# A change to a kernel

A Trainium2 kernel in Tile. Each change is traced through the code before it is run; then its result is given, and at the end why.

## The inputs

From the reference program:

~~~python
D_MODEL = 1024
BATCH = 1
SEQ = 1024
DEPTH = 1
CTX_LEN = 256
GRID_W = 64
CHUNK = 128
ROWS_PER_CHUNK = CHUNK // GRID_W
MIX_W = D_MODEL
S5_W = D_MODEL // 4
GM_W = MIX_W - S5_W
GM_HEAD_DIM = 128
GM_HEADS = GM_W // GM_HEAD_DIM
S5_GROUP = 16
S5_GROUPS = S5_W // S5_GROUP
S5_STATE = 64
IN_COLS = S5_W + 2 * GM_W
N_EXPERTS = 16
CAPACITY_FACTOR = 2
D_FF = 2816
ALPHA = (2.0 * DEPTH) ** 0.25
BETA = (8.0 * DEPTH) ** -0.25
LN_EPS = 1e-6
kernel_name = 'hybrid_gmlp_s5_ecmoe_prefix_dit_block'
_first_inputs = setup_inputs
_narrow_inputs = setup_inputs
~~~

The reference program's inputs, by name, type and shape:

~~~text
x: float32 [1, 1024, 1024]
c: float32 [1, 1024]
ctx: float32 [1, 256, 1024]
c_ctx: float32 [1024]
w_ada: float32 [1, 1024, 6144]
b_ada: float32 [1, 6144]
w_in: float32 [1, 1024, 1792]
gm_ws: float32 [1, 6, 128, 128]
gm_bs: float32 [1, 6, 128]
s5_a_re: float32 [1, 2, 16, 64]
s5_a_im: float32 [1, 2, 16, 64]
s5_log_step: float32 [1, 2, 16]
s5_b_re: float32 [1, 2, 16, 64, 16]
s5_b_im: float32 [1, 2, 16, 64, 16]
s5_c_re: float32 [1, 2, 16, 16, 64]
s5_c_im: float32 [1, 2, 16, 16, 64]
s5_d: float32 [1, 16, 16]
s5_w_glu: float32 [1, 256, 256]
s5_b_glu: float32 [1, 256]
w_out: float32 [1, 1024, 1024]
ln1_g: float32 [1, 1024]
ln1_b: float32 [1, 1024]
w_router: float32 [1, 1024, 16]
moe_w_gate: float32 [1, 16, 1024, 2816]
moe_w_up: float32 [1, 16, 1024, 2816]
moe_w_down: float32 [1, 16, 2816, 1024]
ln2_g: float32 [1, 1024]
ln2_b: float32 [1, 1024]
~~~

## The kernel

This version passes the check below. Parts that the changes do not touch are left out, as marked.

~~~python
import collections
import itertools
import math
from contextlib import ExitStack
import concourse.bass as bass
import concourse.tile as tile
from concourse import mybir
from concourse._compat import with_exitstack
F32 = mybir.dt.float32
F32R = mybir.dt.float32r
BF = mybir.dt.bfloat16
I32 = mybir.dt.int32
AF = mybir.ActivationFunctionType
OP = mybir.AluOpType
PSUM = bass.MemoryType.PSUM
D = 1024
SEQ = 1024
NT = SEQ // 128
E = 16
DFF = 2816
ALPHA = 2.0 ** 0.25
LN_EPS = 1e-6
MAGIC = 12582912.0
PI = math.pi
PPE = 33
# ... lines 26 to 28 left out
AHEAD = 3
NH = 4
NR = 1
FREE = 0, 4, 0, 2, 0, 0, 1, 1
FREE2 = 1
LASTMM = (0, 0), (0, 1), (1, 0), (1, 1), (2, 0), (3, 0), (2, 1), (3, 1)
STEPS = 3
WAIT = 20
LATE = 519, 520
YAT = 7
YSUM = 4
FINAL = 525
BYDVE = 0, 1
SPREAD = 22
WHOLE = 0, 2, 4, 6, 10, 12, 16, 18, 525, 526, 527
SMALL = [("ident", 128), ("combo", 130), ("before", 128), ("cc", 16), ("b_ada", 48), ("gm_bs", 6), ("b_glu", 2),
         ("w_router", 128), ("dcol", 8), ("id2", 16), ("tidx", 8), ("pidx", 1), ("slots", 128)]
LAG = 1, 2, 3, 4
HOLD = 0
EARLY = 2
HDVE = (1,)
def bc(ap, shape):
    return ap.to_broadcast(shape)
class S5:
    def __init__(self, nc, pool, psum, psum_tr, ident, id2, dcol):
        self.nc, self.ps, self.ptr = nc, psum, psum_tr
        self.ident, self.id2, self.dcol = ident, id2, dcol
        self.half = [pool, pool]
    def more(self, pool):
        self.half[1] = pool
    def t(self, name, *shape, tag=None, q=0):
        return self.half[q % 2].tile([128, *shape], F32, name=name, tag=tag or name)
# ... lines 61 to 74 left out
    def cmul(self, o, a, b, t):
        v = self.nc.vector
        v.tensor_tensor(t[0], a[0], b[0], OP.mult)
        v.tensor_tensor(t[1], a[1], b[1], OP.mult)
        v.tensor_tensor(t[2], a[0], b[1], OP.mult)
        v.tensor_tensor(t[3], a[1], b[0], OP.mult)
        v.tensor_tensor(o[0], t[0], t[1], OP.subtract)
        v.tensor_tensor(o[1], t[2], t[3], OP.add)
    def powers(self, out, base, n, t, sq):
# ... lines 84 to 87 left out
        v.tensor_copy(out[1][:, :, 1:2], base[1])
        k, i, cur = 2, 0, base
        while k < n:
            nxt = (sq[0][:, :, i:i + 1], sq[1][:, :, i:i + 1])
            self.cmul(nxt, cur, cur, [x[:, :, 0:1] for x in t])
            m = min(k, n - k)
            self.cmul([o[:, :, k:k + m] for o in out], [o[:, :, 0:m] for o in out],
# ... lines 95 to 98 left out
    def flip(self, out, src, n, order):
        for c in range(2):
            o = out[c].rearrange("p (q d r) k -> p q d r k", q=4, d=2)
            s = src[c].rearrange("p (q d r) k -> p q d r k", q=4, d=2)
            for d in range(2):
                x = s[:, :, d, :, 0:n]
                self.nc.vector.tensor_copy(o[:, :, d], x if order[d] > 0 else x[:, :, :, ::-1])
    def load(self, src):
        self.par = self.t("par", 4, 160, tag="z0").rearrange("p a b -> p (a b)")
        self.nc.sync.dma_start(self.par[:, 0:560], src[:, 0:560])
    def load_c(self, src):
        self.pc = self.t("pc", 2, 256).rearrange("p a b -> p (a b)")
        self.nc.sync.dma_start(self.pc, src[:, 560:1072])
# ... lines 112 to 207 left out
    def tmps(self, *shape):
        n = math.prod(shape)
        x = [self.t(f"tmp{i}", 320)[:, 0:n] for i in range(2)]
        if len(shape) == 3:
            return [y.rearrange("p (a b c) -> p a b c", a=shape[0], b=shape[1]) for y in x]
        return [y.rearrange("p (a b) -> p a b", a=shape[0]) for y in x]
    def cmul2(self, o, a, b, conj=False):
        v = self.nc.vector
        for c in range(0, o[0].shape[1], 2):
# ... lines 217 to 227 left out
    def lift_b(self, q):
        c = slice(4 * q, 4 * q + 4)
        sh = [128, 4, 8, 16]
        self.bl = [self.t(f"bl{i}", 4, 8, 16, tag=f"bp{i}", q=q) for i in range(2)]
        yield from self.cmul2(self.bl, [bc(x[:, c, :, None], sh) for x in self.pb],
                              [bc(x[:, c, None, :], sh) for x in self.bb])
        for i in range(2):
            for gp in range(2):
                rows = slice(64 * gp, 64 * gp + 64)
                self.nc.vector.tensor_scalar(self.bz[i][rows, :, 16 * gp:16 * gp + 16], self.bb[i][rows, c],
                                             -1.0 if i else 1.0, None, op0=OP.mult)
    def turn_b(self):
        blT = [self.t(f"blT{i}", 4, 128) for i in range(2)]
        for i in range(2):
            ps = self.ptr()
            for k in range(4):
                self.nc.tensor.transpose(ps[:, k * 128:(k + 1) * 128], self.bl[i][:, k].rearrange("p j h -> p (j h)"),
                                         self.ident)
            self.nc.scalar.activation(blT[i].rearrange("p c x -> p (c x)"), ps, AF.Copy)
        return blT
    def lift_c(self, q):
        c = slice(4 * q, 4 * q + 4)
        sh = [128, 4, 9, 16]
        cri = [self.pc[:, 256 * i:256 * i + 256].rearrange("p (c h) -> p c h", h=16) for i in range(2)]
        self.cx = [self.t(f"cx{i}", 4, 9, 16, q=q) for i in range(2)]
        yield from self.cmul2(self.cx, [bc(x[:, c, :, None], sh) for x in self.pa],
                              [bc(x[:, c, None, :], sh) for x in cri])
    def phasors(self, q):
        c = slice(4 * q, 4 * q + 4)
        sh = [128, 4, 10, 16]
        e = [self.t(f"e{i}", 4, 160, q=q) for i in range(2)]
        yield from self.cmul2([x.rearrange("p c (a b) -> p c a b", a=10) for x in e],
                   [bc(x[:, c, :, None], sh) for x in self.ea], [bc(x[:, c, None, :], sh) for x in self.eb])
        return e
# ... lines 262 to 358 left out
def block_kernel(ctx: ExitStack, tc: tile.TileContext, a: dict, out: bass.AP):
    nc = tc.nc
    v, act, pe, pool = nc.vector, nc.scalar, nc.tensor, nc.gpsimd
    dram = ctx.enter_context(tc.tile_pool(name="dram", bufs=1, space=bass.MemoryType.DRAM))
    K = ctx.enter_context(tc.tile_pool(name="consts", bufs=1))
    S_ = ctx.enter_context(tc.tile_pool(name="slots", bufs=1))
    ctx.enter_context(tc.manual_schedule())
    pp = tc.tile_pool(name="psum", bufs=1, space=PSUM)
    banks = {"pool": pp.__enter__(), "mm": 2, "sp": 2, "tr": 2, "ac": 1, "rk": 1}
    def bank(name):
        return banks["pool"].tile([128, 512], F32, name=name, bufs=banks[name])
    def mm():
        return bank("mm")
    def trp():
        return bank("tr")
    def acp():
        return bank("ac")
    turn = itertools.cycle(("ac", "rk"))
    def acp2():
        return bank(next(turn))
    x_d = a["x"].rearrange("(t p) d -> t p d", p=128)
    mix_d = dram.tile([NT, 128, 768], F32, name="mix_d")
    n2_d = dram.tile([SEQ, D], F32, name="n2_d")
    tz_d = dram.tile([4, 32, 512], F32, name="tz_d")
    g_d = dram.tile([2, D], F32, name="g_d")
    acc_d = dram.tile([SEQ, D], F32, name="acc_d")
# ... lines 385 to 387 left out
    for h in range(1, 6):
        for i in range(2):
            if h < 4:
                ada_at[pair] = len(src)
                src += [a["w_ada"][8 + 2 * pair], a["w_ada"][9 + 2 * pair]]
                pair += 1
            if h < 5 and i == 0:
                w_at[h + 1] = len(src)
                src.append(a["w_in"][h + 2])
    wo_at = len(src)
    src += [a["w_out"][i] for i in (1, 2, 3, 0)]
    n_pre = len(src)
    seq = []
    for e in range(E):
        for n in range(6):
            g = 2 if n < 5 else 1
            b = e * PPE + n * 6
            seq += [(e, n, "g", j, b + j) for j in range(g)]
            seq += [(e, n, "u", j, b + g + j) for j in range(g)]
            if n:
                seq += [(e, n - 1, "d", j, b - 2 + j) for j in range(2)]
        seq += [(e, 5, "d", 0, e * PPE + 32)]
    queue = [("w", i) for i in range(len(seq))]
    late = [("l2", 0), ("last", 0)] + [("acc", i) for i in range(NT // 2)]
    for i, item in itertools.zip_longest(LATE, late):
        queue.insert(i or len(queue), item)
    queue = [("gate", i) for i in range(4)] + queue
    load_item = {"w": lambda t, i, eng: eng.dma_start(t, a["w_moe"][seq[i][4]]),
                 "gate": lambda t, i, eng: eng.dma_start(t, a["w_ada"][20 + i])}
    raw = {}
    state = {"next": 0}
    turns = dict.fromkeys(("big", "raw", "wh", "wl"), 0)
    free = collections.deque((S_, f"s{i}") for i in (8, 9, 10, 12))
    held = {}
    def slot(name, kind, shape, dtype=F32):
        first, n = {"big": (0, 8), "raw": (8, 2), "wh": (10, 2), "wl": (12, 2)}[kind]
        i = first + turns[kind] % n
        turns[kind] += 1
        return S_.tile(shape, dtype, name=name, tag=f"s{i}")
    def load_next(eng=nc.sync):
        i = state["next"]
        if i < n_pre:
            raw[i] = slot("raw", "big" if i < 8 else "raw", [128, 2048])
            nc.sync.dma_start(raw[i], src[i])
        elif i < n_pre + len(queue):
            item = queue[i - n_pre]
            held[item] = pl, tag = free.popleft()
            raw[item] = pl.tile([128, 2048], F32, name="raw", tag=tag)
            load_item[item[0]](raw[item], item[1], eng)
        state["next"] = i + 1
    def load_to(n, eng=nc.sync):
        while state["next"] < n_pre + n:
            load_next(eng)
    sp = K.tile([128, a["small"].shape[1]], F32, name="sp")
    nc.sync.dma_start(sp, a["small"])
    off = {}
    o = 0
# ... lines 445 to 447 left out
    ident, combo, before = off["ident"], off["combo"], off["before"]
    bcol = off["b_ada"].rearrange("p (c o) -> p c o", o=1)
    w_r = off["w_router"].rearrange("p (k e) -> p k e", e=E)
    mhalf = K.tile([128, 8], F32, name="mhalf")
    v.memset(mhalf, -0.5)
    def stats(x, st, mv, rstd, w=512):
        for i in range(x.shape[1] // w):
            v.bn_stats(st[:, i], x[:, i * w:(i + 1) * w])
        end_stats(st, mv, rstd)
    def end_stats(st, mv, rstd):
        v.bn_aggr(mv, st)
        pool.tensor_scalar(rstd, mv[:, 1:2], LN_EPS, None, op0=OP.add)
        pool.tensor_tensor(rstd, rstd, mhalf[:, 0:1], OP.pow)
    def open_pool(name, side=None):
        c = tc.tile_pool(name=name, bufs=1, side=side) if side else tc.tile_pool(name=name, bufs=1)
        return c, c.__enter__()
    def close(c):
        c.__exit__(None, None, None)
    def finish_stats(st):
        mv = K.tile([128, 2], F32, name="mv", bufs=3)
        rstd = K.tile([128, 1], F32, name="rstd", bufs=3)
        end_stats(st, mv, rstd)
        return mv, rstd
    def row_stats(x):
        st = K.tile([128, 2, 6], F32, name="st", bufs=3)
        for i in range(2):
            v.bn_stats(st[:, i], x[:, i * 512:(i + 1) * 512])
        return finish_stats(st)
# ... lines 476 to 484 left out
    NI = len(items)
    tok, turned, xm = {}, {}, {}
    def tok_load(i):
        if i >= NI:
            return
        kind, t = items[i]
        xt = X_.tile([128, D], F32, name="xt", bufs=3)
        nc.sync.dma_start(xt, x_d[t] if kind == "x" else a["ctx"][t * 128:(t + 1) * 128])
        tok[i] = [xt, None]
    def tok_stats(i):
        if i < NI:
            tok[i][1] = row_stats(tok[i][0])
    def tok_norm(i):
        if i < NI:
            xt, (mv, rstd) = tok[i]
            v.tensor_scalar(xt, xt, mv[:, 0:1], rstd, op0=OP.subtract, op1=OP.mult)
    def tok_turn(i):
        if i >= NI:
            return
        xt = tok.pop(i)[0]
        turned[i] = []
        for half in range(2):
            p = trp()
            for c in range(4):
                k = 4 * half + c
                pe.transpose(p[:, c * 128:(c + 1) * 128], xt[:, k * 128:(k + 1) * 128], ident)
            turned[i].append(p)
    def take(i):
        kind, t = items[i]
        s = slice(t % 2 * 128, t % 2 * 128 + 128)
        return [x[:, :, s] for x in xm[kind, t // 2]]
    def tok_mod(i):
# ... lines 517 to 523 left out
        for half, p in enumerate(turned.pop(i)):
            t = X_.tile([128, 4, 128], F32, name="xmt", bufs=2)
# ... lines 526 to 532 left out
    def ada_piece(i, p):
        t = raw.pop(i).rearrange("p (k n) -> p k n", k=8)
        for r in range(2):
            for c in range(4):
                k = 2 * c + r
                pe.matmul(p[32 * c:32 * c + 32], s_t[:, k, :], t[:, k, :], start=(r == 0), stop=(r == 1),
                          tile_position=(0, 32 * c))
    def ada_pair(i, j, pl, tag, bufs):
        p = mm()
        ada_piece(i, p[:, 0:256])
        ada_piece(j, p[:, 256:512])
        rows = pl.tile([128, 512], F32, name="arow", tag=tag, bufs=bufs)
        act.activation(rows, p, AF.Copy)
        return rows
    def conv_w(i):
        h = slot("wh", "wh", [128, 8, 256], F32R)
        l = slot("wl", "wl", [128, 8, 256], F32R)
        t = raw[i].rearrange("p (k n) -> p k n", k=8)
        act.activation(h, t, AF.Copy)
        v.tensor_tensor(l, t, h.bitcast(F32), OP.subtract)
        return h, l
    def proj(p, xh, xl, w):
        for k in range(8):
            pe.matmul(p, xh[:, k], w[0][:, k], start=(k == 0), stop=False)
            pe.matmul(p, xh[:, k], w[1][:, k], start=False, stop=False)
            pe.matmul(p, xl[:, k], w[0][:, k], start=False, stop=(k == 7))
    zk = Z_.tile([128, 8, 256], F32, name="zk")
    def z_s5(i):
        kind, t = items[i]
        if kind == "c":
            t += 6
        p = mm()
        proj(p[:, 0:256], *take(i), ws5)
        z = X_.tile([128, 256], F32, name="zs5", bufs=2)
        act.activation(z, p[:, 0:256], AF.Copy)
        pool.dma_start(zk[t * 16:(t + 1) * 16], z)
    def by_group(q, t, s):
        act.activation(t[s], zk.rearrange("p j (g h) -> p g j h", h=16)[s, 4 * q:4 * q + 4, ::-1], AF.Copy)
        return t.rearrange("p g j h -> p g (j h)")
    ctx_done, lat_done = [], []
    ready, driven, built, read = [], [], [], []
    def lifted(q):
        yield from s5.lift_b(q)
        yield from s5.lift_c(q)
        while len(driven) < q:
            yield "pause"
        blT = s5.turn_b()
        e = yield from s5.phasors(q)
        ready.append((e, blT))
        yield from s5.toeplitz(q, act.dma_start, tz_d)
        built.append((s5.T, s5.cx))
    def lift_flow():
# ... lines 585 to 587 left out
        U = A_.tile([128, 16, 160], F32, name="U")
        u.append(U)
        c = slice(96, 128)
        for q2 in range(2):
            zts = [by_group(2 * q2 + q, A_.tile([128, 4, 8, 16], F32, name="zt", tag=f"bp{q}"), c) for q in range(2)]
# ... lines 593 to 605 left out
    def s5_flow():
        while not lat_done or not u:
            yield "pause"
        U = u[0]
        for q2 in range(2):
            zts = [by_group(2 * q2 + q, H_.tile([128, 4, 8, 16], F32, name="zt", bufs=2), slice(0, 128))
# ... lines 612 to 619 left out
        yk = Z_.tile([128, 8, 256], F32, name="yk", tag="zk")
        yield "pause"
        for q in range(4):
# ... lines 623 to 628 left out
            P = s5.P
# ... lines 630 to 639 left out
        G_ = later["G"]
        gT = G_.tile([128, 2, SEQ], F32, name="gT")
        wglu = G_.tile([128, 2, 256], F32, name="wglu")
# ... lines 643 to 655 left out
        halves = [(ch, slice(512 * b, 512 * b + 512), (acp2, trp)[b]()) for b in range(2) for ch in range(2)]
# ... lines 657 to 661 left out
        for ch, s, p in halves:
            sg = G_.tile([128, 512], F32, name="sg", bufs=4)
# ... lines 664 to 675 left out
    flows = [lift_flow(), s5_flow()]
    left = [0.0]
    def pull(n):
        left[0] = min(left[0], 0.0) + n
        for f in flows[::-1]:
            while left[0] > 0:
                y = next(f, "pause")
                if y == "pause":
                    break
                left[0] -= y or 1.0
    for _ in range(8):
# ... lines 687 to 693 left out
    s_t = K.tile([128, 8, 32], F32, name="s_t")
    v.memset(s_t, 0.0)
    act.activation(s_t[:, :, 0:2], off["cc"].rearrange("p (k c) -> p k c", c=2), AF.Silu)
    mod1 = K.tile([128, 16, 2], F32, name="mod1")
    mod2 = K.tile([128, 16], F32, name="mod2")
# ... lines 699 to 706 left out
    ws = W_.tile([128, 6, 128], F32, name="ws")
# ... lines 708 to 722 left out
    def head_a(h, t):
        p = mm()
        proj(p[:, 0:256], *take(t + 2), wc)
        uv = W_.tile([128, 256], F32, name="uv", bufs=LAG[3] + 2)
        act.activation(uv, p[:, 0:256], AF.Gelu_apprx_tanh)
        live[h, t] = [uv]
    def head_s(h, t):
        st = W_.tile([128, 1, 6], F32, name="hst", bufs=3)
        mv = W_.tile([128, 2], F32, name="hmv", bufs=3)
        rstd = W_.tile([128, 1], F32, name="hrstd", bufs=3)
        stats(live[h, t][0][:, 128:256], st, mv, rstd, 128)
        live[h, t] += [mv, rstd]
    def head_n(h, t):
        uv, mv, rstd = live[h, t]
        v.tensor_scalar(uv[:, 128:256], uv[:, 128:256], mv[:, 0:1], rstd, op0=OP.subtract, op1=OP.mult)
    def head_p(h, t):
        p = bank("sp")
        pe.matmul(p[:, 0:128], ws[:, h, :], live[h, t][0][:, 128:256], start=True, stop=True)
        live[h, t].append(p)
    def head_m(h, t):
        uv, _, _, p = live.pop((h, t))
        u = uv[:, 0:128]
        v.scalar_tensor_tensor(u, p[:, 0:128], off["gm_bs"][:, h:h + 1], u, op0=OP.add, op1=OP.mult)
        stored.append((mix_d[t, :, h * 128:(h + 1) * 128], u))
    units = [(h, t) for h in range(6) for t in range(NT)]
    NU = len(units)
    def unit(i):
        if i < NU:
            head_a(*units[i])
        for f, lag in zip((head_s, head_n, head_p), LAG):
            if 0 <= i - lag < NU:
                f(*units[i - lag])
        if stored:
            act.dma_start(*stored.pop(0))
        if 0 <= i - LAG[3] < NU:
            head_m(*units[i - LAG[3]])
    arows = {}
    def ada_a(n):
        arows[n] = ada_pair(ada_at[n], ada_at[n] + 1, H_, "arow", 1)
        load_next()
        load_next()
# ... lines 764 to 779 left out
    halves = [slice(0, 512), slice(512, 1024)]
    wo, wo_slots = {}, []
    def conv_wo(i):
        t = raw[wo_at + i].rearrange("p (k n) -> p k n", k=2)
        wo_slots.append([(S_, f"s{(turns['big'] + n) % 8}") for n in range(2)])
        h, l = [slot(n, "big", [128, 2, D], F32R) for n in ("woH", "woL")]
        act.activation(h, t, AF.Copy)
        v.tensor_tensor(l, t, h.bitcast(F32), OP.subtract)
        k = 2 * ((i + 1) % 4)
        wo[k] = h[:, 0], l[:, 0]
        wo[k + 1] = h[:, 1], l[:, 1]
    loaded = {}
    def b_load(t):
        ml = B_.tile([128, 768], F32, name="ml", bufs=2)
        nc.sync.dma_start(ml, mix_d[t])
        xt = B_.tile([128, D], F32, name="xr", bufs=3)
        nc.sync.dma_start(xt, x_d[t])
        loaded[t] = ml, xt
    mixT = {}
    def b_tr(t):
        ml = loaded[t][0]
        mh = B_.tile([128, 6, 128], F32R, name="mh", bufs=2)
        mL = B_.tile([128, 6, 128], F32R, name="mL", bufs=2)
        for c0, n in ((0, 4), (4, 2)):
            p = trp()
            for c in range(n):
                pe.transpose(p[:, c * 128:(c + 1) * 128], ml[:, (c0 + c) * 128:(c0 + c + 1) * 128], ident)
            x = p[:, 0:n * 128].rearrange("p (c k) -> p c k", c=n)
            act.activation(mh[:, c0:c0 + n], x, AF.Copy)
            v.tensor_tensor(mL[:, c0:c0 + n], x, mh[:, c0:c0 + n].bitcast(F32), OP.subtract)
        mixT[t] = mh, mL
    def b_mm(t, half, between=None):
# ... lines 812 to 828 left out
        for i, (k2, half) in enumerate(LASTMM):
# ... lines 830 to 869 left out
    for i in range(NT, NU):
# ... lines 871 to 888 left out
        if len(read) == 4 and not later:
# ... lines 890 to 893 left out
            g1row = B_.tile([128, D], F32, name="g1row")
# ... lines 895 to 899 left out
    for _ in flows[1]:
# ... lines 901 to 904 left out
    R_ = ctx.enter_context(tc.tile_pool(name="route", bufs=1))
    pb2, B2_ = open_pool("phaseB2")
    aff = K.tile([128, NT, E], F32, name="aff")
    rank = K.tile([128, NT, E], F32, name="rank")
    aux = K.tile([128, NT, E, 5], BF, name="aux")
    ones1 = K.tile([128, 1], BF, name="ones1")
    v.memset(ones1, 1.0)
    w_rm = B2_.tile([128, 8, E], F32, name="w_rm")
# ... lines 913 to 916 left out
    shift_r = B2_.tile([1, E], F32, name="shift_r")
    v.tensor_copy(shift_r, p[0:1, 0:E])
    ones32 = B2_.tile([1, 128], F32, name="ones32")
# ... lines 920 to 924 left out
    def b_res(t, half, p):
        if half == 0:
            live_r[t] = [B_.tile([128, D], F32, name="r", bufs=2), None]
            st = K.tile([128, 2, 6], F32, name="st", bufs=3)
            live_r[t][1] = st
        r, st = live_r[t]
# ... lines 931 to 937 left out
    def b_ln(t, store=True):
        r, (mv, rstd) = live_r[t]
        v.scalar_tensor_tensor(r, r, mv[:, 0:1], l1g, op0=OP.subtract, op1=OP.mult)
        v.scalar_tensor_tensor(r, r, rstd, l1b, op0=OP.mult, op1=OP.add)
        act.activation(accst[:, t % 2], r, AF.Copy, scale=ALPHA)
        if store:
            b_store(t)
        live_r[t][1] = row_stats(r)
    def b_store(t):
        act.dma_start(acc_d[t * 128:(t + 1) * 128], accst[:, t % 2])
    def b_norm(t):
        r, (mv, rstd) = live_r.pop(t)
        n2 = B2_.tile([128, D], F32, name="n2", bufs=2)
        v.tensor_scalar(n2, r, mv[:, 0:1], rstd, op0=OP.subtract, op1=OP.mult)
        nc.sync.dma_start(n2_d[t * 128:(t + 1) * 128], n2)
        live_n[t] = n2
    def mod_experts(out, p, k, dve):
        if dve:
            v.tensor_scalar(out, p, mod2[:, 8 + k:9 + k], mod2[:, k:k + 1], op0=OP.mult, op1=OP.add)
        else:
            act.activation(out, p, AF.Identity, scale=mod2[:, 8 + k:9 + k], bias=mod2[:, k:k + 1])
    def b_route_a(t, dve=HDVE):
        n2 = live_n.pop(t)
        hT = [B2_.tile([128, 512], F32, name=f"hT{i}", bufs=2) for i in range(2)]
        for half in range(2):
# ... lines 963 to 971 left out
    def b_route_b(t):
        hT = live_h.pop(t)
        p = acp()
        for k in range(8):
            pe.matmul(p[:, 0:E], hT[k // 4][:, 128 * (k % 4):128 * (k % 4) + 128], w_rm[:, k], start=(k == 0),
                      stop=False)
        pe.matmul(p[:, 0:E], ones32, shift_r, start=False, stop=True)
        live_p[t] = p
    def b_soft(t):
        p = live_p.pop(t)
        sm = B2_.tile([128, 4], F32, name="sm", bufs=2)
        res = B2_.tile([128, E], F32, name="res", bufs=2)
        x = aff[:, t]
        v.tensor_reduce(sm[:, 0:1], p[:, 0:E], axis=mybir.AxisListType.X, op=OP.max)
        v.tensor_scalar(x, p[:, 0:E], sm[:, 0:1], None, op0=OP.subtract)
        act.activation(x, x, AF.Exp)
        v.tensor_reduce(sm[:, 1:2], x, axis=mybir.AxisListType.X, op=OP.add)
        v.reciprocal(sm[:, 2:3], sm[:, 1:2])
        v.tensor_scalar(x, x, sm[:, 2:3], None, op0=OP.mult)
        live_aff[t] = res
    def split_gate(t):
        res, x = live_aff.pop(t), aff[:, t]
        v.tensor_copy(aux[:, t, :, 2], x)
        v.tensor_tensor(res, x, aux[:, t, :, 2], OP.subtract)
        v.tensor_copy(aux[:, t, :, 3], res)
        v.tensor_tensor(res, res, aux[:, t, :, 3], OP.subtract)
        v.tensor_copy(aux[:, t, :, 4], res)
    row = B2_.tile([128, NT, 128], F32, name="affrow")
    ranks = []
    def rank_t(t):
        p = trp()
        pe.transpose(p[:, 0:128], aff[:, t, 0:1].to_broadcast([128, 128]), ident)
        act.activation(row[:, t], p[:, 0:128], AF.Copy)
    def rank_a(t):
        gt = B2_.tile([128, 2 * NT, 128], BF, name="gt")
        if t:
            v.tensor_tensor(gt[:, NT + 1:NT + 1 + t], bc(row[:, t:t + 1], [128, t, 128]),
                            bc(aff[:, 0:t, 0:1], [128, t, 128]), OP.is_le)
        s = aff[:, t, 0:1]
        v.tensor_scalar(gt[:, 0:t + 1], row[:, 0:t + 1], s, None, op0=OP.is_lt)
        v.scalar_tensor_tensor(gt[:, NT], row[:, t], s, before, op0=OP.is_equal, op1=OP.mult)
        live_gt[t] = gt
    def rank_b(t):
        if t == 0:
            ranks.append(bank("rk"))
        p, gt = ranks[0], live_gt.pop(t)
        for c in range(t + 1):
            pe.matmul(p[:, c:c + 1], gt[:, c], ones1, start=(t == 0), stop=False)
        for c in range(t):
            pe.matmul(p[:, t:t + 1], gt[:, NT + 1 + c], ones1, start=False, stop=False)
        pe.matmul(p[:, t:t + 1], gt[:, NT], ones1, start=False, stop=(t == NT - 1))
    accst = Z_.tile([128, 2, D], F32, name="accst", tag="zk")
    l1g = B2_.tile([128, D], F32, name="l1g")
    l1b = B2_.tile([128, D], F32, name="l1b")
# ... lines 1026 to 1055 left out
    def gate2(i, pl, tag, bufs):
        items = [("gate", 2 * i + j) for j in range(2)]
        arows[6 + i] = ada_pair(*items, pl, tag, bufs)
        free.extend(held[j] for j in items)
    def between(i):
        for _ in range(FREE[i]):
# ... lines 1062 to 1073 left out
    for half, p in enumerate(b_mm_last(t, between)):
# ... lines 1075 to 1082 left out
    for _ in range(FREE2):
# ... lines 1084 to 1102 left out
    C_ = ctx.enter_context(tc.tile_pool(name="phaseC", bufs=1))
    pp = tc.tile_pool(name="psumC", bufs=1, space=PSUM)
# ... lines 1105 to 1108 left out
    def rank_rest():
        scr = C_.tile([128, 1024], F32, name="scr", tag="place")
# ... lines 1111 to 1121 left out
        def count(m, n):
            p = bank("rk")
            q = p[:, 0:n * E].rearrange("p (c e) -> p c e", e=E)
            for t in range(NT):
                pe.matmul(q, onesb, m[:, t], start=(t == 0), stop=(t == NT - 1))
            return q
        def ahead(m):
            p = bank("rk")
            q = p[:, 0:NT * E].rearrange("p (t e) -> p t e", e=E)
            pe.matmul(q, beforeb, m, start=True, stop=False)
            for t in range(NT - 1):
                pe.matmul(q[:, t + 1:], onesb, bc(m[:, t:t + 1], [128, NT - 1 - t, E]), start=False,
                          stop=(t == NT - 2))
            return q
# ... lines 1136 to 1154 left out
        for _ in range(11):
# ... lines 1156 to 1171 left out
        v.tensor_scalar(rank[:, :, 1:E], key[:, :, 1:E], 1024.0, None, op0=OP.add)
    route = {}
    def route_flow(e):
        oh = R_.tile([128, NT, 128], BF, name="oh", bufs=1)
        if e:
            v.tensor_tensor(oh, bc(slots[:, None, :], [128, NT, 128]), bc(rank[:, :, e:e + 1], [128, NT, 128]),
                            OP.is_equal)
        else:
            for c in range(NT):
                v.tensor_scalar(oh[:, c], slots, rank[:, c, 0:1], None, op0=OP.is_equal)
        yield
        p = trp()
        for c in range(NT):
            pe.matmul(p[:, 0:5], oh[:, c], aux[:, c, e, :], start=(c == 0), stop=(c == NT - 1))
        ax = R_.tile([128, 8], F32, name="ax", bufs=3)
        idx = R_.tile([128, 1], I32, name="idx", bufs=3)
        v.tensor_copy(ax[:, 1:5], p[:, 1:5])
        v.scalar_tensor_tensor(idx, p[:, 0:1], 128.0, ax[:, 1:2], op0=OP.mult, op1=OP.add)
        v.tensor_tensor(ax[:, 5:6], ax[:, 2:3], ax[:, 3:4], OP.add)
        v.tensor_tensor(ax[:, 6:7], ax[:, 5:6], ax[:, 4:5], OP.add)
        xg = C_.tile([128, D], F32, name="xg", tag="yt")
        pool.indirect_dma_start(out=xg, out_offset=None, in_=n2_d,
                                in_offset=bass.IndirectOffsetOnAxis(ap=idx[:, :1], axis=0))
        for i in range(WAIT if e > 1 else 5):
            yield "gather" if i == 0 else None
        XH = C_.tile([128, 8, 128], F32R, name="XH", bufs=2)
        XL = C_.tile([128, 8, 128], F32R, name="XL", bufs=2)
        ts = []
        for half in range(2):
            p = trp()
            for c in range(4):
                k = 4 * half + c
                pe.transpose(p[:, c * 128:(c + 1) * 128], xg[:, k * 128:(k + 1) * 128], ident)
            t = C_.tile([128, 4, 128], F32, name="xgt", tag="arow", bufs=2)
            for c in range(4):
                mod_experts(t[:, c], p[:, c * 128:(c + 1) * 128], 4 * half + c, e == 0 and half)
            ts.append(t)
            yield
        for half in range(2):
            s = slice(4 * half, 4 * half + 4)
            act.activation(XH[:, s], ts[half], AF.Copy)
            v.tensor_tensor(XL[:, s], ts[half], XH[:, s].bitcast(F32), OP.subtract)
        route[e] = XH, XL, ax, idx, ts
    def load_acc(t, i, eng):
        for u in range(2):
            r = 256 * i + 128 * u
            nc.sync.dma_start(t[:, D * u:D * u + D], acc_d[r:r + 128])
    def load_last(t, i, eng):
        idx = route[E - 1][3]
        pool.indirect_dma_start(out=t[:, 0:D], out_offset=None, in_=acc_d,
                                in_offset=bass.IndirectOffsetOnAxis(ap=idx[:, :1], axis=0))
    load_item |= {"acc": load_acc, "last": load_last, "l2": lambda t, i, eng: None}
    l2rows = []
    def spread_l2():
        l2 = raw["l2", 0]
        for i in range(2):
            for m in halves:
                p = mm()
                r = slice(32 * i, 32 * i + 1)
                pe.matmul(p, combo[r, 2:130], l2rows[0][r, m], start=True, stop=True)
                act.activation(l2[:, D * i:][:, m], p, AF.Copy)
    out_f = out.rearrange("o t d -> (o t) d")
    def last_stats(x, dve):
        if dve:
            mv, rstd = row_stats(x)
            yield mv[:, 0:1], rstd
            yield
            return
        st = C_.tile([128, 5], F32, name="fst", bufs=4)
        act.activation(R_.tile([128, D], BF, name="junk", tag="oh"), x, AF.Copy, accum_out=st[:, 0:1])
        pool.tensor_scalar(st[:, 1:2], st[:, 0:1], 1.0 / D, None, op0=OP.mult)
        pool.tensor_scalar(st[:, 4:5], st[:, 0:1], -1.0 / D, None, op0=OP.mult)
        yield st[:, 1:2], st[:, 3:4]
        act.activation(R_.tile([128, D], BF, name="junk", tag="oh"), x, AF.Square, bias=st[:, 4:5], scale=1.0,
                       accum_out=st[:, 2:3])
        pool.tensor_scalar(st[:, 3:4], st[:, 2:3], 1.0 / D, LN_EPS, op0=OP.mult, op1=OP.add)
        pool.tensor_tensor(st[:, 3:4], st[:, 3:4], mhalf[:, 0:1], OP.pow)
        yield
    def last_flow():
        l2g, l2b = raw["l2", 0][:, 0:D], raw["l2", 0][:, D:]
        yt = C_.tile([128, D], F32, name="yt")
        work = [raw["acc", t // 2][:, D * (t % 2):][:, 0:D] for t in range(NT)]
        work.insert(YAT, yt)
        flows, sts, n = [], [], 0
        def stats_first(i):
            if i < len(work):
                flows.append(last_stats(work[i], i in BYDVE))
                sts.append(next(flows[i]))
        def norm_last(i):
            for m in [slice(0, D)] if i + 1 < len(work) else halves:
                x = work[i][:, m]
                v.scalar_tensor_tensor(x, x, sts[i][1], l2b[:, m], op0=OP.mult, op1=OP.add)
                if i != YAT:
                    t = i - (i > YAT)
                    nc.sync.dma_start(out_f[128 * t:128 * t + 128, m], x)
        def norm_first(i):
            v.scalar_tensor_tensor(work[i], work[i], sts[i][0], l2g, op0=OP.subtract, op1=OP.mult)
        stats_first(0)
        stats_first(1)
        next(flows[0])
        yield
        next(flows[1])
        norm_first(0)
        yield
        norm_first(1)
        norm_last(0)
        yield
        stats_first(2)
        for i in range(2, len(work)):
            if i == YSUM:
                for half, m in enumerate(halves):
                    v.scalar_tensor_tensor(yt[:, m], cur["y"][half], ax[:, 6:7], g2row[:, m], op0=OP.mult, op1=OP.mult)
                v.tensor_tensor(yt, yt, raw["last", 0][:, 0:D], OP.add)
            stats_first(i + 1)
            next(flows[i])
            norm_first(i)
            norm_last(i - 1)
        norm_last(len(work) - 1)
        pool.indirect_dma_start(out=out_f, out_offset=bass.IndirectOffsetOnAxis(ap=route[E - 1][3][:, :1], axis=0),
                                in_=yt, in_offset=None)
        yield
    conv = {}
    cpos = [0]
    def conv_next():
        if cpos[0] >= len(seq):
            return
        i = cpos[0]
        cpos[0] += 1
        x = raw.pop(("w", i))
        if i in WHOLE:
            conv[i] = x, None
            return
        h = C_.tile([128, 2048], F32R, name="eh", bufs=NH)
        pl, tag = spare[0]
        l = pl.tile([128, 2048], F32R, name="el", tag=tag)
        spare[0], held["w", i] = held["w", i], spare[0]
        act.activation(h, x, AF.Copy)
        v.tensor_tensor(l, x, h.bitcast(F32), OP.subtract)
        conv[i] = h, l
    at = {q[:4]: i for i, q in enumerate(seq)}
    def hidden_t(n):
        hs = cur.pop(("hid", n))
        nk = 4 if n < 5 else 2
        p = trp()
        for c in range(nk):
            pe.transpose(p[:, c * 128:(c + 1) * 128], hs[:, c * 128:(c + 1) * 128], ident)
        if at[e, n, "d", 0] in WHOLE:
            t = C_.tile([128, 512], F32, name="t", tag="tH", bufs=2)
            act.activation(t[:, 0:nk * 128], p[:, 0:nk * 128], AF.Copy)
            cur["t", n] = t, None
            return
        tH = C_.tile([128, 512], F32R, name="tH", bufs=2)
        tL = C_.tile([128, 512], F32R, name="tL", bufs=2)
        act.activation(tH[:, 0:nk * 128], p[:, 0:nk * 128], AF.Copy)
        v.tensor_tensor(tL[:, 0:nk * 128], p[:, 0:nk * 128], tH[:, 0:nk * 128].bitcast(F32), OP.subtract)
        cur["t", n] = tH, tL
    ranking = rank_rest()
    for y in route_flow(0):
        if y == "gather":
            gate2(1, C_, "hs", 2)
            for k in range(max(EARLY, STEPS)):
                if k < STEPS:
                    next(ranking)
                if k < EARLY:
                    conv_next()
            while free:
                load_next(pool)
    for _ in range(AHEAD - EARLY):
        conv_next()
    nxt = None
    cur = {}
    n_scat = 0
    for i, (e, n, kind, j, _) in enumerate(seq):
        XH, XL, ax, idx, XW = route[e]
        if n == 0 and kind == "g" and j == 0:
            nxt = itertools.chain(iter([None] * HOLD) if e == 0 else (), ranking if e == 0 else (), route_flow(e + 1) if e + 1 < E else ())
            cur["y"] = [acp(), acp()]
        h, l = conv.pop(i)
        if kind == "g" and j == 1 and n > 0:
            hidden_t(n - 1)
        if kind == "d" and n > 2 and j == 1:
            hidden_t(n + 1)
        if kind in "gu":
            if j == 0:
                cur[kind] = mm()
            w = 512 if n < 5 else 256
            kk = 2048 // w
            hh = h.rearrange("p (k n) -> p k n", k=kk)
            p = cur[kind][:, 0:w]
            if l is not None:
                ll = l.rearrange("p (k n) -> p k n", k=kk)
            for c in range(kk):
                k = kk * j + c
                if l is None:
                    pe.matmul(p, XW[k // 4][:, k % 4], hh[:, c], start=(k == 0), stop=(k == 7))
                    continue
                pe.matmul(p, XH[:, k], hh[:, c], start=(k == 0), stop=False)
                pe.matmul(p, XH[:, k], ll[:, c], start=False, stop=False)
                pe.matmul(p, XL[:, k], hh[:, c], start=False, stop=(k == 7))
            if k == 7 and kind == "g":
                hs = C_.tile([128, 512], F32, name="hs", bufs=2)
                act.activation(hs[:, 0:w], p, AF.Silu)
                cur["hs"] = hs
            elif k == 7:
                hs = cur["hs"]
                v.tensor_tensor(hs[:, 0:w], p, hs[:, 0:w], OP.mult)
                cur["hid", n] = hs
        else:
            tH, tL = cur["t", n]
            hh = h.rearrange("p (k n) -> p k n", k=2)
            if l is not None:
                ll = l.rearrange("p (k n) -> p k n", k=2)
            for c in range(2):
                k = 2 * j + c
                first = n == 0 and k == 0
                last = n == 5 and k == 1
                sl = slice(k * 128, (k + 1) * 128)
                for half in range(2):
                    y = cur["y"][half]
                    m = slice(512 * half, 512 * half + 512)
                    if l is None:
                        pe.matmul(y, tH[:, sl], hh[:, c, m], start=first, stop=last)
                        continue
                    pe.matmul(y, tH[:, sl], hh[:, c, m], start=first, stop=False)
                    pe.matmul(y, tH[:, sl], ll[:, c, m], start=False, stop=False)
                    pe.matmul(y, tL[:, sl], hh[:, c, m], start=False, stop=last)
            if n == 5:
                if e == E - 1:
                    break
                yt = C_.tile([128, D], F32, name="yt", bufs=1)
                for half in range(2):
                    m = slice(512 * half, 512 * half + 512)
                    v.scalar_tensor_tensor(yt[:, m], cur["y"][half], ax[:, 6:7], g2row[:, m], op0=OP.mult,
                                           op1=OP.mult)
                pool.indirect_dma_start(out=acc_d, out_offset=bass.IndirectOffsetOnAxis(ap=idx[:, :1], axis=0),
                                        in_=yt, in_offset=None, compute_op=OP.add)
        free.append(held["w", i])
        load_next()
        if i == 0:
            ada_b(7)
        if i == 8:
            g2row = C_.tile([128, D], F32, name="g2row")
            nc.sync.dma_start(g2row, bc(g_d[1:2], [128, D]))
        if i == len(seq) - 60:
            l2rows.append(C_.tile([128, D], F32, name="l2rows", tag="place"))
            for r in range(2):
                nc.sync.dma_start(l2rows[0][32 * r:32 * r + 1], a["lnrows"][2 + r:3 + r])
        if i == len(seq) - SPREAD:
            spread_l2()
        if i == FINAL:
            tail = last_flow()
        if i >= FINAL:
            next(tail)
        next(nxt, None)
        conv_next()
        if n == 5 and kind == "d":
            for _ in nxt:
                pass
    for _ in tail:
        pass
    pp.__exit__(None, None, None)
def kernel(**inputs):
    import numpy as _np
# ... lines 1435 to 1441 left out
    def kp(w):
        return w.reshape(-1, 128, w.shape[1]).transpose(1, 0, 2)
    def split(w, n):
        p, k, m = w.shape
        return w.reshape(p, k, m // n, n).transpose(2, 0, 1, 3).reshape(m // n, p, k * n)
# ... lines 1447 to 1454 left out
    for h in range(6):
        s = slice(128 * h, 128 * h + 128)
        chunks.append(_np.concatenate([u[:, :, s], vv[:, :, s]], axis=2))
    arr["w_in"] = _np.stack([c.reshape(128, 2048) for c in chunks])
    arr["gm_ws"] = g["gm_ws"][0].transpose(2, 0, 1)
    arr["w_glu"] = kp(g["s5_w_glu"][0])
    arr["w_out"] = kp(g["w_out"][0]).reshape(128, 4, 2, D).transpose(1, 0, 2, 3).reshape(4, 128, 2048)
    arr["lnrows"] = _np.concatenate([g["ln1_g"], g["ln1_b"], g["ln2_g"], g["ln2_b"]], axis=0)
    def cols(m):
        m = m.reshape(2, 4, 2, 2, 64, *m.shape[3:])
        m = _np.moveaxis(m, (3, 4, 1, 0, 2), (0, 1, 2, 3, 4))
        return m.reshape(128, -1)
    ls = _np.broadcast_to(g["s5_log_step"][0][:, :, None], (2, 16, 64))
    arr["s5par"] = _np.concatenate(
        [cols(g["s5_a_re"][0]), cols(g["s5_a_im"][0]), cols(ls), cols(g["s5_b_re"][0]), cols(g["s5_b_im"][0]),
         cols(g["s5_c_re"][0].transpose(0, 1, 3, 2)), cols(g["s5_c_im"][0].transpose(0, 1, 3, 2))], axis=1)
    combo = _np.zeros((128, 130), f32)
    for r in range(4):
# ... lines 1473 to 1478 left out
    id2[0:32] = _np.tile(_np.eye(16, dtype=f32), (2, 1))
# ... lines 1480 to 1514 left out
    for name, x in arr.items():
        x = con(x)
        arrays[f"in_{name}"] = x
        args[name] = nc.dram_tensor(f"in_{name}", x.shape, _mybir.dt.from_np(x.dtype), kind="ExternalInput").ap()
    o = nc.dram_tensor("out_0", (1, SEQ, D), _mybir.dt.float32, kind="ExternalOutput").ap()
# ... lines 1520 to 1524 left out
~~~

## The check

Each version is built for the chip and then run in the instruction-level simulator with its race detector on. The run must end, and the outputs must be finite and agree with the reference within bounds. A version can fail by a data race, a semaphore race, a deadlock, NaN or inf, wrong values, a read of memory that it has not written, or a refusal by the build. The simulator fills memory that was never written with NaN and refuses most reads of bytes that still belong to an earlier tile. Tile gives a tile its slot at its first write; tiles of one tag take their slots in the order in which the code first writes them, while other ready work may be reordered; a deadlock over slots is found when the kernel is built.

## Change 1, to the kernel above

~~~diff
--- before.py
+++ after.py
@@ -34,13 +34,10 @@
 LASTMM = (0, 0), (0, 1), (1, 0), (1, 1), (2, 0), (3, 0), (2, 1), (3, 1)
 STEPS = 3
 WAIT = 20
-LATE = 519, 520
-YAT = 7
-YSUM = 4
-FINAL = 525
-BYDVE = 0, 1
-SPREAD = 22
-WHOLE = 0, 2, 4, 6, 10, 12, 16, 18, 525, 526, 527
+LATE = 494
+FINAL = range(507, 527, 2)
+SPREAD = 28
+WHOLE = 0, 2, 4, 6, 10, 12, 16, 18, 508, 511, 514, 517, 520, 523, 525, 526, 527
 SMALL = [("ident", 128), ("combo", 130), ("before", 128), ("cc", 16), ("b_ada", 48), ("gm_bs", 6), ("b_glu", 2),
          ("w_router", 128), ("dcol", 8), ("id2", 16), ("tidx", 8), ("pidx", 1), ("slots", 128)]
 LAG = 1, 2, 3, 4
@@ -409,8 +406,7 @@
         seq += [(e, 5, "d", 0, e * PPE + 32)]
     queue = [("w", i) for i in range(len(seq))]
     late = [("l2", 0), ("last", 0)] + [("acc", i) for i in range(NT // 2)]
-    for i, item in itertools.zip_longest(LATE, late):
-        queue.insert(i or len(queue), item)
+    queue[LATE:LATE] = late
     queue = [("gate", i) for i in range(4)] + queue
     load_item = {"w": lambda t, i, eng: eng.dma_start(t, a["w_moe"][seq[i][4]]),
                  "gate": lambda t, i, eng: eng.dma_start(t, a["w_ada"][20 + i])}
@@ -1212,15 +1208,13 @@
             act.activation(XH[:, s], ts[half], AF.Copy)
             v.tensor_tensor(XL[:, s], ts[half], XH[:, s].bitcast(F32), OP.subtract)
         route[e] = XH, XL, ax, idx, ts
-    def load_acc(t, i, eng):
-        for u in range(2):
-            r = 256 * i + 128 * u
-            nc.sync.dma_start(t[:, D * u:D * u + D], acc_d[r:r + 128])
-    def load_last(t, i, eng):
-        idx = route[E - 1][3]
-        pool.indirect_dma_start(out=t[:, 0:D], out_offset=None, in_=acc_d,
-                                in_offset=bass.IndirectOffsetOnAxis(ap=idx[:, :1], axis=0))
-    load_item |= {"acc": load_acc, "last": load_last, "l2": lambda t, i, eng: None}
+    load_item |= dict.fromkeys(("acc", "last", "l2"), lambda t, i, eng: None)
+    def load_late():
+        for i in range(NT // 2):
+            pool.dma_start(raw["acc", i].rearrange("p (u d) -> p u d", u=2),
+                           acc_d[256 * i:256 * i + 256].rearrange("(u p) d -> p u d", u=2))
+        pool.indirect_dma_start(out=raw["last", 0][:, 0:D], out_offset=None, in_=acc_d,
+                                in_offset=bass.IndirectOffsetOnAxis(ap=route[E - 1][3][:, :1], axis=0))
     l2rows = []
     def spread_l2():
         l2 = raw["l2", 0]
@@ -1231,65 +1225,46 @@
                 pe.matmul(p, combo[r, 2:130], l2rows[0][r, m], start=True, stop=True)
                 act.activation(l2[:, D * i:][:, m], p, AF.Copy)
     out_f = out.rearrange("o t d -> (o t) d")
-    def last_stats(x, dve):
-        if dve:
-            mv, rstd = row_stats(x)
-            yield mv[:, 0:1], rstd
-            yield
-            return
-        st = C_.tile([128, 5], F32, name="fst", bufs=4)
-        act.activation(R_.tile([128, D], BF, name="junk", tag="oh"), x, AF.Copy, accum_out=st[:, 0:1])
-        pool.tensor_scalar(st[:, 1:2], st[:, 0:1], 1.0 / D, None, op0=OP.mult)
-        pool.tensor_scalar(st[:, 4:5], st[:, 0:1], -1.0 / D, None, op0=OP.mult)
-        yield st[:, 1:2], st[:, 3:4]
-        act.activation(R_.tile([128, D], BF, name="junk", tag="oh"), x, AF.Square, bias=st[:, 4:5], scale=1.0,
-                       accum_out=st[:, 2:3])
-        pool.tensor_scalar(st[:, 3:4], st[:, 2:3], 1.0 / D, LN_EPS, op0=OP.mult, op1=OP.add)
-        pool.tensor_tensor(st[:, 3:4], st[:, 3:4], mhalf[:, 0:1], OP.pow)
-        yield
     def last_flow():
         l2g, l2b = raw["l2", 0][:, 0:D], raw["l2", 0][:, D:]
+        work = [raw["acc", t // 2][:, D * (t % 2):][:, 0:D] for t in range(NT)]
+        sts, stores = [], []
+        for k in range(NT + 2):
+            if k < NT:
+                st = C_.tile([128, 5], F32, name="fst", bufs=4)
+                sts.append(st)
+                act.activation(R_.tile([128, D], BF, name="junk", tag="oh"), work[k], AF.Copy, accum_out=st[:, 0:1])
+                pool.tensor_scalar(st[:, 1:2], st[:, 0:1], 1.0 / D, None, op0=OP.mult)
+                pool.tensor_scalar(st[:, 4:5], st[:, 0:1], -1.0 / D, None, op0=OP.mult)
+            if 0 < k <= NT:
+                st = sts[k - 1]
+                act.activation(R_.tile([128, D], BF, name="junk", tag="oh"), work[k - 1], AF.Square, bias=st[:, 4:5],
+                               scale=1.0, accum_out=st[:, 2:3])
+                pool.tensor_scalar(st[:, 3:4], st[:, 2:3], 1.0 / D, LN_EPS, op0=OP.mult, op1=OP.add)
+                pool.tensor_tensor(st[:, 3:4], st[:, 3:4], mhalf[:, 0:1], OP.pow)
+            if k > 1:
+                x, st = work[k - 2], sts[k - 2]
+                v.scalar_tensor_tensor(x, x, st[:, 1:2], l2g, op0=OP.subtract, op1=OP.mult)
+                v.scalar_tensor_tensor(x, x, st[:, 3:4], l2b, op0=OP.mult, op1=OP.add)
+                stores.append((128 * (k - 2), x))
+            if state["next"] >= n_pre + len(queue):
+                while stores:
+                    r, x = stores.pop(0)
+                    nc.sync.dma_start(out_f[r:r + 128], x)
+            yield
+    def last_rows():
+        l2g, l2b = raw["l2", 0][:, 0:D], raw["l2", 0][:, D:]
         yt = C_.tile([128, D], F32, name="yt")
-        work = [raw["acc", t // 2][:, D * (t % 2):][:, 0:D] for t in range(NT)]
-        work.insert(YAT, yt)
-        flows, sts, n = [], [], 0
-        def stats_first(i):
-            if i < len(work):
-                flows.append(last_stats(work[i], i in BYDVE))
-                sts.append(next(flows[i]))
-        def norm_last(i):
-            for m in [slice(0, D)] if i + 1 < len(work) else halves:
-                x = work[i][:, m]
-                v.scalar_tensor_tensor(x, x, sts[i][1], l2b[:, m], op0=OP.mult, op1=OP.add)
-                if i != YAT:
-                    t = i - (i > YAT)
-                    nc.sync.dma_start(out_f[128 * t:128 * t + 128, m], x)
-        def norm_first(i):
-            v.scalar_tensor_tensor(work[i], work[i], sts[i][0], l2g, op0=OP.subtract, op1=OP.mult)
-        stats_first(0)
-        stats_first(1)
-        next(flows[0])
-        yield
-        next(flows[1])
-        norm_first(0)
-        yield
-        norm_first(1)
-        norm_last(0)
-        yield
-        stats_first(2)
-        for i in range(2, len(work)):
-            if i == YSUM:
-                for half, m in enumerate(halves):
-                    v.scalar_tensor_tensor(yt[:, m], cur["y"][half], ax[:, 6:7], g2row[:, m], op0=OP.mult, op1=OP.mult)
-                v.tensor_tensor(yt, yt, raw["last", 0][:, 0:D], OP.add)
-            stats_first(i + 1)
-            next(flows[i])
-            norm_first(i)
-            norm_last(i - 1)
-        norm_last(len(work) - 1)
-        pool.indirect_dma_start(out=out_f, out_offset=bass.IndirectOffsetOnAxis(ap=route[E - 1][3][:, :1], axis=0),
-                                in_=yt, in_offset=None)
-        yield
+        st = K.tile([128, 2, 6], F32, name="st", bufs=3)
+        for half, m in enumerate(halves):
+            v.scalar_tensor_tensor(yt[:, m], cur["y"][half], ax[:, 6:7], g2row[:, m], op0=OP.mult, op1=OP.mult)
+            v.tensor_tensor(yt[:, m], yt[:, m], raw["last", 0][:, m], OP.add)
+            v.bn_stats(st[:, half], yt[:, m])
+        mv, rstd = finish_stats(st)
+        v.scalar_tensor_tensor(yt, yt, mv[:, 0:1], l2g, op0=OP.subtract, op1=OP.mult)
+        v.scalar_tensor_tensor(yt, yt, rstd, l2b, op0=OP.mult, op1=OP.add)
+        pool.indirect_dma_start(out=out_f, out_offset=bass.IndirectOffsetOnAxis(ap=idx[:, :1], axis=0), in_=yt,
+                                in_offset=None)
     conv = {}
     cpos = [0]
     def conv_next():
@@ -1326,6 +1301,7 @@
         v.tensor_tensor(tL[:, 0:nk * 128], p[:, 0:nk * 128], tH[:, 0:nk * 128].bitcast(F32), OP.subtract)
         cur["t", n] = tH, tL
     ranking = rank_rest()
+    tail = last_flow()
     for y in route_flow(0):
         if y == "gather":
             gate2(1, C_, "hs", 2)
@@ -1381,22 +1357,22 @@
             hh = h.rearrange("p (k n) -> p k n", k=2)
             if l is not None:
                 ll = l.rearrange("p (k n) -> p k n", k=2)
-            for c in range(2):
+            for half, c in itertools.product(range(2), range(2)):
                 k = 2 * j + c
                 first = n == 0 and k == 0
                 last = n == 5 and k == 1
                 sl = slice(k * 128, (k + 1) * 128)
-                for half in range(2):
-                    y = cur["y"][half]
-                    m = slice(512 * half, 512 * half + 512)
-                    if l is None:
-                        pe.matmul(y, tH[:, sl], hh[:, c, m], start=first, stop=last)
-                        continue
-                    pe.matmul(y, tH[:, sl], hh[:, c, m], start=first, stop=False)
-                    pe.matmul(y, tH[:, sl], ll[:, c, m], start=False, stop=False)
-                    pe.matmul(y, tL[:, sl], hh[:, c, m], start=False, stop=last)
+                y = cur["y"][half]
+                m = halves[half]
+                if l is None:
+                    pe.matmul(y, tH[:, sl], hh[:, c, m], start=first, stop=last)
+                    continue
+                pe.matmul(y, tH[:, sl], hh[:, c, m], start=first, stop=False)
+                pe.matmul(y, tH[:, sl], ll[:, c, m], start=False, stop=False)
+                pe.matmul(y, tL[:, sl], hh[:, c, m], start=False, stop=last)
             if n == 5:
                 if e == E - 1:
+                    last_rows()
                     break
                 yt = C_.tile([128, D], F32, name="yt", bufs=1)
                 for half in range(2):
@@ -1416,19 +1392,17 @@
             l2rows.append(C_.tile([128, D], F32, name="l2rows", tag="place"))
             for r in range(2):
                 nc.sync.dma_start(l2rows[0][32 * r:32 * r + 1], a["lnrows"][2 + r:3 + r])
+        if i == len(seq) - PPE:
+            load_late()
         if i == len(seq) - SPREAD:
             spread_l2()
-        if i == FINAL:
-            tail = last_flow()
-        if i >= FINAL:
+        if i in FINAL:
             next(tail)
         next(nxt, None)
         conv_next()
         if n == 5 and kind == "d":
             for _ in nxt:
                 pass
-    for _ in tail:
-        pass
     pp.__exit__(None, None, None)
 def kernel(**inputs):
     import numpy as _np
~~~

### Trace

1. The diff, hunk by hunk.
- Constants: `LATE = 494`, `FINAL = range(507, 527, 2)`, `SPREAD = 28`. `WHOLE` gains 508, 511, 514, 517, 520, 523. `YAT`, `YSUM`, `BYDVE` go.
- Queue: all six late items are spliced in at 494.
- Loaders: late items issue nothing when popped. `load_late()` fills the four `acc` tiles and `last` from the pool queue.
- `last_flow`: ScalarE sums for all 8 blocks, `fst` tiles, `junk` in tag `oh`, stores on sync. New `last_rows` handles `yt`, with `K` tile `st`.
- `tail` is created early.
- Down matmuls: half becomes the outer loop, c the inner one.
- Main loop: `last_rows()` before the break, `load_late()` at 495, `spread_l2()` at 500, `next(tail)` on `FINAL`. The final drain of `tail` is removed.

2. Sequence positions. `len(seq)` is 16·33 = 528, and expert 15 starts at 495. n=0: 495-498. n=1: g 499,500, u 501,502, d 503,504. n=2: g 505,506, u 507,508, d 509,510. n=3: g 511,512, u 513,514, d 515,516. n=4: g 517,518, u 519,520, d 521,522. n=5: g 523, u 524, then d of n=4 at 525,526, and d of n=5 at 527. The scatter of expert 14 is at 14·33+32 = 494.

3. How many loads precede iteration i? The full queue has 4+528+6 = 538 items. The old kernel reads `raw["l2", 0]` at i = 506, its item sat at 4+519 = 523, and each iteration makes one `load_next`. Thus 507+L0 ≥ 524, so L0 ≥ 17. The four gates are included in L0, so at least 13 weight slots circulate.

4. Do the late tiles exist before use? New indices are 498 to 503. With L0 = 17, item 498 is taken when i+18 = 499, at i = 481, and 503 at i = 486. `load_late` at i = 528-33 = 495 and `spread_l2` at 500 both come afterwards. A larger L0 only makes this earlier, so no KeyError arises.

5. Do six withheld slots starve the weights? After i = 486 the weights loaded number i+1+17-10 = i+8, indices up to i+7. `conv_next` starts with three conversions and at trip i pops item i+3. At i = 490 it wants 493, and 497 is loaded. Each trip appends one slot before `load_next` pops one, so `free` is never empty. The last weight, queue item 537, is taken at i = 520, and conversion of 527 happens at i = 524. The supply suffices.

6. Could a late tile share its tag with a later tile before its own first write? Its tag came out of `free` and is in `held[item]`. In the main loop only `held["w", i]` is appended back, and the `spare` swap exchanges weight slots only. Nothing else takes that tag, so delaying the first write to 495 or 500 creates no slot inversion. The former occupant's last reader is a matmul at i ≤ 486, ahead of the write.

7. `load_late` operands. The destination `"p (u d) -> p u d"` is 128 partitions by 2 by 1024 inside a 2048-column row, so partitions are in dim 0. The source `"(u p) d -> p u d"` maps u=0 to rows 256i..+127 and u=1 to the following 128. That matches `work[t] = raw["acc", t // 2][:, D * (t % 2):]`. Both sides are F32, with no cast.

8. Are `acc_d` contents ready at 495? The scatter-add of expert 14 was written in program order at 494. The Trainium skill's DMA page warns that two DMAs on one queue are not ordered and that an accumulate beside another access loses data, so queue order is no help here. The access is to the Tile-managed tensor `dram.tile(... name="acc_d")`, whose read-after-write dependency yields a completion wait. Expert 15 does not scatter into `acc_d`: `e == E - 1` breaks first. No later write follows.

9. Is `route[E - 1][3]` set at 495? By 494 `next(nxt, None)` on each trip and `for _ in nxt: pass` have finished `route_flow(15)`. `idx` has bufs=3 and no later expert allocates it. Closed.

10. New `WHOLE` entries against the operand choice. A `d` entry would have to agree for both j, since `hidden_t` tests only `at[e, n, "d", 0]`. By step 2, 508, 514, 520 are u with j=1, 511 and 517 are g with j=0, and 523 is g of n=5. None is d. The pair 525/526 and the single 527 remain consistent.
At 508, kk = 4 and k = 4..7: `XW[1][:, 0..3]` against F32 `hh`, no start, stop at k=7. Item 507 opened the bank with start at k=0. At 523, w = 256, kk = 8, k = 0..7 and XW[0], XW[1] are used. At 511, start falls at k=0 and 512 closes with the split form. Flags form one group each time.

11. Does XW of expert 15 still hold its data? `ts` is tag `arow`, bufs=2, two tiles per expert. The next taker would be `route_flow(16)`, which `e + 1 < E` excludes. `ada_b` is left out, but its only printed call in this loop is at i = 0. The data survives to 523.

12. Whole items skip the `eh` and spare slots, and their `raw` tile stays in `held["w", i]` until the matmul, when it is appended. Fewer `eh` tiles are live than before; no new slot wait.

13. `spread_l2` at 500 takes four `mm` banks from three. Is a group open? 500 is g, j=1: k=7 is reached and the Silu into `hs` is emitted before this call. u opens at 501 with a fresh `mm()`. `l2rows` was loaded at 468. No partial sum is overwritten.

14. Generator trips. `FINAL` is 507, 509, ..., 525: ten values, and the loop yields for k = 0..9, ten times. No StopIteration. k=0 (507): sums of work 0. k=4 (515): sum of 4, square of 3, normalise 2. k=9 (525): normalise work 7 only. l2 was written at 500 and acc at 495.

15. Are stores lost without the drain? The condition needs 538 loads: i+18 ≥ 538, so i ≥ 520. At k=7 (521) six pending stores go out, then one each at 523 and 525. After k=9 the list is empty, and all eight 128-row blocks are stored.

16. `fst` life: tile k is last read at k+2, so three are live against bufs=4. Column 0 feeds 1 and 4, column 2 feeds 3; each has a writer before its reader. `junk` is 1024 BF in a tag sized 8·128 BF, and `oh` was last read in `route_flow(15)`. The pool works on SBUF columns only.

17. Down loop order. For half 0, c = 0,1 and then half 1, c = 0,1. Each half has its own `acp()` bank, start occurs at n=0,k=0 for both and stop at n=5,k=1. Within a bank the order is the old one, and, the banks being separate, neither clearing of bits touches the other bank.

18. `last_rows` after 527: `cur["y"]` is complete. `yt` gets gate·y·g2row plus `raw["last", 0]` from 495. Each `bn_stats` reads its freshly written half, `finish_stats` aggregates, and the affine uses l2g, l2b. `ax` and `idx` are the outer loop's, holding route[15]. Each DVE instruction has at most one PSUM tensor.
The scatter to `out_f` must land after the row stores. Both write one DRAM output in program order, and Tile tracks the write-after-write. Stale normalised rows are then replaced by the 128 correct ones.

19. Forecast. No fault was found. Riskiest is the early read of `acc_d` on the pool queue beside the expert-14 accumulate; it closes on the `acc_d` tile dependency, with `if e == E - 1: ... break` preventing a later accumulate. Slot counts and generator trips also agree. A pass is expected, with residual doubt on the left-out initial slot setup.

Verdict before the run: it passes the check (chance of passing: 87 in 100).

### Result

The version passed the check.

## Why change 1 passed

A near version produced NaN or inf:

~~~text
output 0 (1, 1024, 1024): relative error nan (under 2e-2 is asked for); farthest at (0, 640, 0): nan for 6.245261192321777; 340992 of 1048576 elements are not finite
~~~

From that version to this one:

~~~diff
--- before.py
+++ after.py
@@ -1248,5 +1248,5 @@
                 v.scalar_tensor_tensor(x, x, st[:, 3:4], l2b, op0=OP.mult, op1=OP.add)
                 stores.append((128 * (k - 2), x))
-            if state["next"] == n_pre + len(queue):
+            if state["next"] >= n_pre + len(queue):
                 while stores:
                     r, x = stores.pop(0)
~~~

The easiest break is the row stores. `last_flow` parks every normalised block in `stores` and sends them only once `state["next"]` has reached `n_pre + len(queue)`. `load_next` ends with `state["next"] = i + 1` even after the queue is exhausted, so the counter passes that total and keeps rising. The generator is resumed only at odd trips of `range(507, 527, 2)`. The test `>=` stays true from the first flush on, so later blocks go out one per resume, the last at 525.

With `==` the test holds for one trip only. The message counts 340992 non-finite elements, which is 333 rows of 1024, and names row 640, the start of block 5. Blocks 5, 6 and 7 are 384 rows; the other 51 were evidently filled by the scatter in `last_rows`. So the single flush came at k = 6 (trip 519) and sent blocks 0 to 4. At k = 7, 8 and 9 the counter was already past the total, and the last three blocks never left SBUF.

The deciding rule comes from the code: a condition on a counter that keeps growing, where it has to hold on every later resume, must be tested with an inequality. The NaN fill of unwritten output comes from the check's description. The passing run also bears out that `acc_d` reads, slots and the ten resumes hold in the simulator.

On a chip. No chip run of this version is shown, and a pass in the simulator leaves that open.

The trace in hindsight. The forecast was right. Step 15 decided it: the store condition must stay true through k = 9, and all eight blocks then leave.

Step 15 is false in "i ≥ 520" and "At k=7 (521) six pending stores go out". The near run puts the counter at the total at 519, so five stores go out at k = 6, then one each at 521, 523 and 525. Step 5 is false in "is taken at i = 520"; the last weight is taken at 519. Its count "i+1+17-10 = i+8, indices up to i+7" is one short as well: the weights loaded number i+9, with indices up to i+8, so the supply is larger than stated. All of these rested on 17, only a lower bound from step 3, while the starting count hangs on left-out lines; the message implies 18.

The result settles for the simulator the doubt over the left-out slot setup and the early `acc_d` read.

To carry over. When deferred stores are gated on a load counter inside a generator resumed only on some trips, check whether the counter runs past its total and whether the condition holds on every later resume, including the last.
